# GpSimd input loads split into two-row pieces framed as single packets, with load semaphore counts rescaled

A Trainium2 kernel in Tile, reviewed for correctness before it was run.

## The reference

~~~python
import numpy as np
def setup_inputs():
    batch, heads, seq_q, seq_k = 16, 8, 256, 256
    return {
        "x": np.random.randn(batch, heads, seq_q, seq_k).astype(np.float32),
        "lengths": np.random.randint(seq_k // 2, seq_k, size=batch).astype(np.int32),
    }
def reference(x: np.ndarray, lengths: np.ndarray) -> np.ndarray:
    batch, heads, seq_q, seq_k = x.shape
    result = np.zeros_like(x)
    for b in range(batch):
        length = lengths[b]
        masked = x[b, :, :, :length].copy()
        masked = masked - np.max(masked, axis=-1, keepdims=True)
        exp_masked = np.exp(masked)
        result[b, :, :, :length] = exp_masked / np.sum(exp_masked, axis=-1, keepdims=True)
    return result.astype(np.float32)
import numpy as _np_drawn
_drawn = setup_inputs
def setup_inputs():
    _np_drawn.random.seed(256373062)
    return _drawn()
~~~

## The kernel before

This version passed the check below.

~~~python
from contextlib import ExitStack
import concourse.bass as bass
import concourse.tile as tile
from concourse import bass_utils, mybir
from concourse._compat import with_exitstack
F32 = mybir.dt.float32
BF16 = mybir.dt.bfloat16
I32 = mybir.dt.int32
ALU = mybir.AluOpType
AX = mybir.AxisListType.X
EXP = mybir.ActivationFunctionType.Exp
DVE = mybir.EngineType.DVE
ACT = mybir.EngineType.Activation
POOL = mybir.EngineType.Pool
@with_exitstack
def kernel_body(
    ctx: ExitStack,
    tc: tile.TileContext,
    x: bass.AP,
    lengths: bass.AP,
    out: bass.AP,
):
    nc = tc.nc
    P = nc.NUM_PARTITIONS
    batch, heads, seq_q, seq_k = x.shape
    rows = heads * seq_q
    assert rows % P == 0
    nt = rows // P
    half = nt // 2
    quarter = nt // 4
    lump = quarter
    x_f = x.rearrange("b h q k -> b (h q) k").rearrange("b (p t) k -> b p t k", p=P)
    out_f = out.rearrange("b h q k -> b (h q) k").rearrange("b (p t) k -> b p t k", p=P)
    slots = 8
    ahead = 4
    assert ahead == 4 and slots == 8 and batch == 16
    def batch_of(pos):
        return pos + 1 if pos < ahead - 1 else {ahead - 1: 15, 15: 0}.get(pos, pos)
    widths = list(range(160, 248, 8))
    low = widths[0]
    mid = seq_k // 2
    big = 1.0e30
    def parts(b):
        if b == 0:
            cuts = [0, 2, quarter, half, nt]
        elif b < 8:
            cuts = [0, half, half + quarter, nt]
        elif b < 13 or b == batch - 1:
            cuts = [0, half, nt]
        else:
            cuts = [0, nt]
        return [slice(i, j) for i, j in zip(cuts, cuts[1:])]
    pool = ctx.enter_context(tc.tile_pool(name="all", bufs=1))
    psum = ctx.enter_context(tc.tile_pool(name="psum", bufs=1, space=bass.MemoryType.PSUM))
    xt = pool.tile([P, slots, nt, seq_k], F32, name="xt")
    word64 = pool.tile([1, batch], mybir.dt.int64, name="word64")
    word = word64.bitcast(I32)
    len_b = pool.tile([1, batch], BF16, name="len_b")
    ones = pool.tile([1, P], BF16, name="ones")
    len_f = psum.tile([P, batch], F32, name="len_f")
    len_s = pool.tile([P, batch], F32, name="len_s")
    iota_i = pool.tile([P, seq_k], I32, name="iota_i")
    down = pool.tile([P, seq_k], F32, name="down")
    row_sum = pool.tile([P, slots, nt], F32, name="row_sum")
    inv_sum = pool.tile([P, batch, nt], F32, name="inv_sum")
    warm = pool.tile([P, 1], F32, name="warm")
    seed = pool.tile([1, 2], F32, name="seed")
    sum_low, sum_high = 1.0e-15, 1.0e30
    ones_c = pool.tile([P, 1], BF16, name="ones_c")
    ends = pool.tile([P, 3], F32, name="ends")
    bad = pool.tile([P, 3], BF16, name="bad")
    count = psum.tile([1, 3], F32, name="count")
    redo = pool.tile([1, 1], F32, name="redo")
    redo_bits = redo.bitcast(I32)
    neg_max = pool.tile([P, nt], F32, name="neg_max")
    sum_g = pool.tile([P, nt], F32, name="sum_g")
    inv_g = pool.tile([P, nt], F32, name="inv_g")
    sem = lambda n: ctx.enter_context(nc.semaphore(n))
    late = 13
    s_st = [sem("s_st0"), sem("s_st1")]
    s_late = sem("s_late")
    s_last = sem("s_last")
    n_st = [64 * (len(range(par, late, 2)) + 2) for par in range(2)]
    with tc.tile_critical(no_gpsimd_drain=True):
        s_word = sem("s_word")
        s_ones = sem("s_ones")
        s_lenb = sem("s_lenb")
        s_lenf = sem("s_lenf")
        s_ld = [sem(f"s_ld{k}") for k in range(3)]
        s_sw = [sem("s_sw0"), sem("s_sw1")]
        s_iota = sem("s_iota")
        s_fill = sem("s_fill")
        s_v = sem("s_v")
        s_min = sem("s_min")
        s_lump = sem("s_lump")
        s_exp = [sem("s_exp0"), sem("s_exp1")]
        s_out = sem("s_out")
        s_bad = sem("s_bad")
        s_count = sem("s_count")
        s_redo = sem("s_redo")
        g_ld = sem("g_ld")
        g_v = sem("g_v")
        g_exp = sem("g_exp")
        g_out = sem("g_out")
        g_st = sem("g_st")
        def length(engine, at):
            return nc.values_load(
                at,
                engines=[engine],
                skip_runtime_bounds_check_because="compared with constants, never an address",
            )
        nc.scalar.dma_start(out=word64, in_=lengths[None, :]).then_inc(s_word, 16)
        for h in range(2):
            s = slice(h * half, (h + 1) * half)
            nc.sync.dma_start(out=xt[:, 0, s], in_=x_f[batch_of(0), :, s]).then_inc(s_ld[h], 16)
        for b in range(batch):
            s_b = s_st[b % 2] if b < late else s_late if b < batch - 1 else s_last
            for s in parts(b):
                nc.sync.wait_ge(s_out, 2 * b + (s.stop - 1) // half + 1)
                if b == 0 and s.start == 2:
                    nc.sync.wait_ge(s_min, 3)
                if 2 <= b < late and s.start == 0:
                    nc.sync.wait_ge(s_b, 64 * (b // 2 + 2))
                nc.sync.dma_start(
                    out=out_f[batch_of(b), :, s, :], in_=xt[:, b % slots, s, :]
                ).then_inc(s_b, 16 * (1 if b == 0 else (s.stop - s.start) // quarter))
        for par in range(2):
            nc.sync.wait_ge(s_st[par], n_st[par])
        nc.sync.wait_ge(s_late, 64 * (batch - 1 - late))
        def pick(v, b, slot, par, ws, landed):
            if len(ws) == 1:
                w = ws[0]
                nc.gpsimd.wait_ge(s_sw[par], landed)
                nc.gpsimd.dma_start(
                    out=xt[:, slot, :, :w], in_=x_n[:, b, :, :w]
                ).then_inc(s_sw[par], 16)
                return
            m = (len(ws) - 1) // 2
            with nc.gpsimd.If(v <= ws[m]):
                pick(v, b, slot, par, ws[: m + 1], landed)
            with nc.gpsimd.Else():
                pick(v, b, slot, par, ws[m + 1 :], landed)
        x_n = x_f.rearrange("b p t c -> p b t c")
        x_g = x_f.rearrange("b p t c -> p b (t c)")
        o_g = out_f.rearrange("b p t c -> p b (t c)")
        nc.gpsimd.iota(
            iota_i, pattern=[[1, seq_k]], base=0, channel_multiplier=0
        ).then_inc(s_iota, 1)
        nc.gpsimd.memset(ones, 1.0).then_inc(s_ones, 1)
        nc.gpsimd.memset(ones_c, 1.0).then_inc(s_ones, 1)
        for par in range(2):
            nc.gpsimd.memset(seed[:, par : par + 1], 0.0).then_inc(s_st[par], 128)
        nc.gpsimd.wait_ge(s_v, 2)
        def fill(b):
            nc.gpsimd.memset(xt[:, b, :, low:], 0.0).then_inc(s_fill, 1)
        fill(ahead)
        for b in range(1, ahead):
            nc.gpsimd.dma_start(out=xt[:, b], in_=x_f[batch_of(b)]).then_inc(
                s_sw[b - 1] if b < 3 else s_ld[2], 16
            )
        nc.gpsimd.wait_ge(s_word, 16)
        for b in range(ahead + 1, slots):
            fill(b)
        nc.gpsimd.wait_ge(s_fill, slots - ahead)
        with nc.Fori(16, 16 * (batch // 2 - 1), 16, engines=[POOL]) as landed:
            for par in range(2):
                n = landed // 8 + (ahead - 2 + par)
                b = n % 15 if par == 1 else n
                nc.gpsimd.wait_ge(s_st[par], 4 * landed)
                v_len = length(POOL, word[0:1, bass.ds(2 * b, 1)])
                pick(v_len, bass.ds(b, 1), bass.ds(n % slots, 1), par, widths + [seq_k], landed)
        nc.tensor.wait_ge(s_ones, 2)
        nc.tensor.wait_ge(s_lenb, 1)
        nc.tensor.matmul(len_f, lhsT=ones, rhs=len_b, start=True, stop=True).then_inc(s_lenf, 1)
        nc.tensor.wait_ge(s_bad, 3)
        nc.tensor.matmul(count, lhsT=ones_c, rhs=bad, start=True, stop=True).then_inc(s_count, 1)
        v = 0
        def step(ins):
            nonlocal v
            v += 1
            ins.then_inc(s_v, 1)
        nc.vector.wait_ge(s_iota, 1)
        step(
            nc.vector.tensor_scalar(
                out=down, in0=iota_i, scalar1=0.5, scalar2=-big, op0=ALU.add, op1=ALU.mult
            )
        )
        nc.vector.wait_ge(s_word, 16)
        nc.vector.tensor_copy(out=len_b, in_=word[:, ::2]).then_inc(s_lenb, 1)
        nc.vector.wait_ge(s_lenf, 1)
        step(
            nc.vector.tensor_scalar(
                out=len_s, in0=len_f, scalar1=big, scalar2=None, op0=ALU.mult
            )
        )
        nc.vector.wait_ge(s_v, v)
        def clip(b, s, lo, hi):
            t = xt[:, b % slots, s, lo:hi]
            return nc.vector.scalar_tensor_tensor(
                out=t,
                in0=down[:, None, lo:hi].to_broadcast([P, s.stop - s.start, hi - lo]),
                scalar=len_s[:, batch_of(b) : batch_of(b) + 1],
                in1=t,
                op0=ALU.add,
                op1=ALU.min,
            )
        def mask(b, s):
            if b == 0:
                nc.vector.wait_ge(s_ld[s.start // half], 16)
            elif b == ahead - 1:
                nc.vector.wait_ge(s_ld[2], 16)
            else:
                par = (b - 1 if b < ahead else b) % 2
                nc.vector.wait_ge(s_sw[par], 16 * max(b // 2, 1))
            clip(b, s, mid, seq_k).then_inc(s_min, 1)
        def total(b):
            nc.vector.wait_ge(s_lump, b + 1)
            nc.vector.tensor_reduce(
                out=row_sum[:, b % slots, :lump],
                in_=xt[:, b % slots, :lump, :],
                op=ALU.add,
                axis=AX,
            ).then_inc(s_exp[0], 1)
        def divide(b, h):
            s = slice(h * half, (h + 1) * half)
            nc.vector.wait_ge(s_exp[h], (2 - h) * (b + 1))
            step(nc.vector.reciprocal(out=inv_sum[:, b, s], in_=row_sum[:, b % slots, s]))
            nc.vector.wait_ge(s_v, v)
            t = xt[:, b % slots, s, :]
            nc.vector.tensor_tensor(
                out=t,
                in0=t,
                in1=inv_sum[:, b, s, None].to_broadcast([P, half, seq_k]),
                op=ALU.mult,
            ).then_inc(s_out, 1)
        mask(0, slice(0, half))
        mask(0, slice(half, nt))
        total(0)
        for b in range(batch):
            first = b != 1
            if first:
                divide(b, 0)
            if b + 1 < batch:
                mask(b + 1, slice(0, nt))
            if not first:
                divide(b, 0)
            divide(b, 1)
            if b + 1 < batch:
                total(b + 1)
        invs = inv_sum.rearrange("p b t -> p (b t)")
        checks = (
            (invs, ALU.max, 1.0 / sum_low, ALU.is_gt),
            (invs, ALU.min, 1.0 / sum_high, ALU.is_lt),
            (len_s, ALU.min, mid * big, ALU.is_lt),
        )
        for k, (values, op, _, _) in enumerate(checks):
            step(nc.vector.tensor_reduce(out=ends[:, k : k + 1], in_=values, op=op, axis=AX))
        nc.vector.wait_ge(s_v, v)
        for k, (_, _, edge, op) in enumerate(checks):
            nc.vector.tensor_scalar(
                out=bad[:, k : k + 1],
                in0=ends[:, k : k + 1],
                scalar1=edge,
                scalar2=None,
                op0=op,
            ).then_inc(s_bad, 1)
        nc.vector.wait_ge(s_count, 1)
        nc.vector.tensor_reduce(out=redo, in_=count, op=ALU.add, axis=AX).then_inc(s_redo, 1)
        g_t = xt[:, 0]
        nc.vector.wait_ge(s_redo, 1)
        v_redo = length(DVE, redo_bits[0:1, 0:1])
        with nc.vector.If(v_redo < 1):
            pass
        with nc.vector.Else():
            with nc.Fori(0, batch, 1, engines=[DVE]) as i:
                nc.vector.wait_ge(g_ld, 16 * i + 16)
                nc.vector.scalar_tensor_tensor(
                    out=g_t,
                    in0=down[:, None, :].to_broadcast([P, nt, seq_k]),
                    scalar=len_s[:, bass.ds(i, 1)],
                    in1=g_t,
                    op0=ALU.add,
                    op1=ALU.min,
                ).then_inc(g_v, 1)
                nc.vector.wait_ge(g_v, 3 * i + 1)
                nc.vector.tensor_reduce(
                    out=neg_max, in_=g_t, op=ALU.max, axis=AX, negate=True
                ).then_inc(g_v, 1)
                nc.vector.wait_ge(g_exp, nt * i + nt)
                nc.vector.reciprocal(out=inv_g, in_=sum_g).then_inc(g_v, 1)
                nc.vector.wait_ge(g_v, 3 * i + 3)
                nc.vector.tensor_tensor(
                    out=g_t,
                    in0=g_t,
                    in1=inv_g[:, :, None].to_broadcast([P, nt, seq_k]),
                    op=ALU.mult,
                ).then_inc(g_out, 1)
        nc.scalar.activation(out=warm, in_=nc.const_aps.tensor(0.0, (P, 1), F32), func=EXP)
        with nc.Fori(0, batch // slots, 1, engines=[ACT]) as turn:
            for slot in range(slots):
                for h in range(2):
                    if slot == 0:
                        nc.scalar.wait_ge(s_min, (slots + 1 - h) * turn + (h + 1))
                    elif h == 0:
                        nc.scalar.wait_ge(s_min, slots * turn + (slot + 2))
                    if h == 0:
                        e = xt[:, slot, :lump, :]
                        nc.scalar.activation(out=e, in_=e, func=EXP).then_inc(s_lump, 1)
                    for j in range(h * half + lump * (1 - h), (h + 1) * half):
                        e = xt[:, slot, j, :]
                        ins = nc.scalar.activation(
                            out=e, in_=e, func=EXP, accum_out=row_sum[:, slot, j : j + 1]
                        )
                    ins.then_inc(s_exp[h], 1)
        nc.scalar.wait_ge(s_redo, 1)
        a_redo = length(ACT, redo_bits[0:1, 0:1])
        with nc.scalar.If(a_redo >= 1):
            for par in range(2):
                nc.scalar.wait_ge(s_st[par], n_st[par])
            nc.scalar.wait_ge(s_late, 64 * (batch - 1 - late))
            nc.scalar.wait_ge(s_last, 64)
            with nc.Fori(0, batch, 1, engines=[ACT]) as i:
                nc.scalar.dma_start(out=g_t, in_=x_g[:, bass.ds(i, 1)]).then_inc(g_ld, 16)
                nc.scalar.wait_ge(g_v, 3 * i + 2)
                with nc.Fori(0, nt, 1, engines=[ACT]) as t:
                    e = g_t[:, bass.ds(t, 1), :]
                    nc.scalar.activation(
                        out=e,
                        in_=e,
                        func=EXP,
                        bias=neg_max[:, bass.ds(t, 1)],
                        accum_out=sum_g[:, bass.ds(t, 1)],
                    ).then_inc(g_exp, 1)
                nc.scalar.wait_ge(g_out, i + 1)
                nc.scalar.dma_start(out=o_g[:, bass.ds(i, 1)], in_=g_t).then_inc(g_st, 16)
                nc.scalar.wait_ge(g_st, 16 * i + 16)
    with tc.tile_critical(no_gpsimd_drain=True):
        nc.sync.wait_ge(s_last, 64)
_INS = ['x', 'lengths']
_OUTS = [((16, 8, 256, 256), 'float32')]
def kernel(**inputs):
    import numpy as _np
    import concourse.bacc as _bacc
    import concourse.tile as _tile
    from concourse import mybir as _mybir
    from concourse.bass_utils import run_bass_kernel_spmd as _run
    nc = _bacc.Bacc("TRN2", target_bir_lowering=False, num_devices=1)
    arrays, args = {}, []
    for name in _INS:
        a = _np.ascontiguousarray(inputs[name])
        if a.dtype.kind in "iu":
            a = a.astype(_np.int64)
        arrays[f"in_{name}_dram"] = a
        args.append(nc.dram_tensor(f"in_{name}_dram", a.shape, _mybir.dt.from_np(a.dtype), kind="ExternalInput").ap())
    for i, (shape, dtype) in enumerate(_OUTS):
        dt = _mybir.dt.from_np(_np.dtype(dtype))
        args.append(nc.dram_tensor(f"out_{i}_dram", shape, dt, kind="ExternalOutput").ap())
    with _tile.TileContext(nc) as tc:
        kernel_body(tc, *args)
    r = _run(nc, [arrays], core_ids=[0])
    got = tuple(r.results[0][f"out_{i}_dram"] for i in range(len(_OUTS)))
    return got[0]
~~~

## The change

The loads that GpSimd issues inside its loop are each cut into eight DMAs of two rows per partition, with `single_packet=True`, so that the short runs of a length-trimmed load are framed together. A full-width load stays one DMA because its rows are contiguous, and it adds the whole `16 * pieces` itself. Every batch therefore still adds one fixed amount to its load semaphore. The waits on GpSimd and VectorE are scaled by `pieces` to match.

~~~diff
--- before.py
+++ after.py
@@ -28,8 +28,10 @@
     nt = rows // P
     half = nt // 2
     quarter = nt // 4
     lump = quarter
+    piece = 2
+    pieces = nt // piece
     x_f = x.rearrange("b h q k -> b (h q) k").rearrange("b (p t) k -> b p t k", p=P)
     out_f = out.rearrange("b h q k -> b (h q) k").rearrange("b (p t) k -> b p t k", p=P)
     slots = 8
     ahead = 4
@@ -129,12 +131,19 @@
         nc.sync.wait_ge(s_late, 64 * (batch - 1 - late))
         def pick(v, b, slot, par, ws, landed):
             if len(ws) == 1:
                 w = ws[0]
-                nc.gpsimd.wait_ge(s_sw[par], landed)
-                nc.gpsimd.dma_start(
-                    out=xt[:, slot, :, :w], in_=x_n[:, b, :, :w]
-                ).then_inc(s_sw[par], 16)
+                nc.gpsimd.wait_ge(s_sw[par], landed * pieces)
+                if w == seq_k:
+                    nc.gpsimd.dma_start(
+                        out=xt[:, slot, :, :w], in_=x_n[:, b, :, :w]
+                    ).then_inc(s_sw[par], 16 * pieces)
+                    return
+                for k in range(pieces):
+                    s = slice(k * piece, (k + 1) * piece)
+                    nc.gpsimd.dma_start(
+                        out=xt[:, slot, s, :w], in_=x_n[:, b, s, :w], single_packet=True
+                    ).then_inc(s_sw[par], 16)
                 return
             m = (len(ws) - 1) // 2
             with nc.gpsimd.If(v <= ws[m]):
                 pick(v, b, slot, par, ws[: m + 1], landed)
@@ -155,9 +164,9 @@
             nc.gpsimd.memset(xt[:, b, :, low:], 0.0).then_inc(s_fill, 1)
         fill(ahead)
         for b in range(1, ahead):
             nc.gpsimd.dma_start(out=xt[:, b], in_=x_f[batch_of(b)]).then_inc(
-                s_sw[b - 1] if b < 3 else s_ld[2], 16
+                s_sw[b - 1] if b < 3 else s_ld[2], 16 * pieces
             )
         nc.gpsimd.wait_ge(s_word, 16)
         for b in range(ahead + 1, slots):
             fill(b)
@@ -207,12 +216,12 @@
         def mask(b, s):
             if b == 0:
                 nc.vector.wait_ge(s_ld[s.start // half], 16)
             elif b == ahead - 1:
-                nc.vector.wait_ge(s_ld[2], 16)
+                nc.vector.wait_ge(s_ld[2], 16 * pieces)
             else:
                 par = (b - 1 if b < ahead else b) % 2
-                nc.vector.wait_ge(s_sw[par], 16 * max(b // 2, 1))
+                nc.vector.wait_ge(s_sw[par], 16 * pieces * max(b // 2, 1))
             clip(b, s, mid, seq_k).then_inc(s_min, 1)
         def total(b):
             nc.vector.wait_ge(s_lump, b + 1)
             nc.vector.tensor_reduce(
~~~

## The check

The check is the build for the chip, then a run in the instruction-level simulator with its race detector on. The run must end, and the outputs must be finite and agree with the reference within bounds. The ways it can end:

A. it passes
B. a data race: two accesses to the same memory (SBUF, PSUM or DRAM) that nothing orders, a PSUM bank conflict among them
C. a semaphore race: a wait that different increments can meet, or an increment or clear that is not ordered with a wait and can change what the wait sees
D. deadlock or hang: instructions wait on each other for ever, whether the build finds the cycle, the simulator stops, or the run times out
E. NaN or inf turns up in an output or on the way
F. wrong values: finite, but they differ from the reference by more than the check allows
G. a read of memory that was never written or still holds another tile's data, or an access out of bounds
H. the build refuses the kernel: no space, an operand or instruction that the hardware rules do not allow, or a check of the builder such as low-precision accumulation
I. the chip stops the program with an error

## The review, before the run

With `rows = 2048`, `nt = 16`, so `piece = 2` and `pieces = 8`. The slices 0:2 through 14:16 cover all 16 rows once.

**Counts on `s_sw`.** The preloads of positions 1 and 2 now add 16 * 8 = 128 to `s_sw[0]` and `s_sw[1]`. Each trip adds 8 * 16 = 128 in a trimmed leaf, or 128 at once in the `w == seq_k` leaf.
- The loop runs `landed` = 16, 32, ..., 96. The GpSimd wait `landed * pieces` is 128, 256, ..., 768, exactly the total of all earlier loads of that parity.
- The VectorE wait `16 * pieces * max(b // 2, 1)` gives 128 for b = 1 and 2, 256 for b = 4 and 5, and 896 for b = 14 and 15.
- The final total is 128 + 6 * 128 = 896 on each parity, so no wait starves.

**Position 3.** Its preload adds 128 to `s_ld[2]`, and `mask` waits for `16 * pieces` = 128. `s_ld[0]` and `s_ld[1]` still carry 16 each from SyncE, and their wait of 16 is unchanged.

**Several DMAs in flight on one semaphore.** Eight pieces now share `s_sw[par]`. No threshold lies inside a group; every wait is a multiple of 128. The next group is issued only after `wait_ge(s_sw[par], landed * pieces)`, so increments of a later batch cannot fill in for a missing piece. The output stores already used this pattern on `s_st`, with several unwaited parts and a wait only on their sum.

**Large increment on one DMA.** The Trainium skill's DMA page says that Pool adds the excess over 16 for a software-generated DMA. The remaining 16 still come from the data engines, so reaching the full multiple of 128 still means the data landed. The earlier version used 64 on SyncE DMAs and 128 on a memset. An increment of 128 on a GpSimd DMA is new, but nothing shown forbids it.

**Slot reuse in `xt`.** The wait `wait_ge(s_st[par], 4 * landed)` still precedes all eight pieces. At `landed = 48` (position 8, slot 0) it needs 192: the 128 seed plus 64 from position 0's stores. The pieces write disjoint rows. VectorE touches the slot only after the full count.

**Uninitialised bytes.** The narrowest load is 160 columns, and `fill` zeroes `low:` in slots 4 to 7. GpSimd waits for `s_fill` before the loop. Slots 0 to 3 were loaded whole. On reuse, columns past `w` hold older finite results, which `clip` covers. Nothing here moved.

**Shapes.** Both sides are `[128, 1, 2, w]`. The outermost dimension is 128, so all 16 DMA engines take part. Each gets 8 partitions * 2 rows = 16 runs of 640 to 960 bytes. Even if each run were cut in two, that is 32 plus the semaphore descriptor, below the 64-descriptor packet ceiling in the skill's DMA page.

**Expressions in branches.** `landed * pieces` is lowered inside an If leaf. Address expressions such as `bass.ds(n % slots, 1)` were already lowered there, and `4 * landed` was already a wait value. Each trimmed leaf now has eight register-addressed DMAs, but each address is used once, so register pressure should not build up.

**Deadlock.** In its loop GpSimd waits on its own earlier loads and on stores from SyncE. The dependency graph is the same as before, with scaled numbers.

**Numerics.** Masking, exponentials, sums, division and the redo path are unchanged, and the same bytes arrive in the same places.

The place that deserves least trust is `single_packet=True` on a register-addressed `nc.gpsimd.dma_start`, together with the increment `16 * pieces` on a GpSimd DMA. A builder rule against either would stop the build. The sizes chosen stay well inside the known limits.

Chances: A 0.83, B 0.02, C 0.03, D 0.02, E 0.005, F 0.01, G 0.01, H 0.07, I 0.005.

Forecast: A

## The result

The version passed the check. It also gave the right result on a Trainium2 chip.

## Which parts matter

Each of these was run through the same check:

- the change without its part at lines 133 to 136 (from `nc.gpsimd.wait_ge(s_sw[par], landed)`) of the kernel before: failed with a semaphore race ("SemaphoreRace: Pool (I-1345) waits for semaphore $111 s_sw0 >= 16, which can be met part-way through Pool (I-186) (incremented it to 128): on hardware the wait may pass before all of it has landed.")
- the change without its part at lines 211 to 214 (from `nc.vector.wait_ge(s_ld[2], 16)`) of the kernel before: failed with a semaphore race ("SemaphoreRace: DVE (I-572) waits for semaphore $111 s_sw0 >= 16, which can be met part-way through Pool (I-186) (incremented it to 128): on hardware the wait may pass before all of it has landed.")

## Why

The change rests on one invariant: every batch loaded through `s_sw[par]` adds 128 to it in all, and every wait on that semaphore is a multiple of 128. With `rows = 2048` and `nt = 16`, `pieces` is 8, so a group of eight DMAs of 16 and one DMA of `16 * pieces` weigh the same.

**The wait on GpSimd.** `nc.gpsimd.wait_ge(s_sw[par], landed * pieces)` asks for 128, 256, ..., 768 over the six trips, with `landed` from 16 to 96. At each trip that is exactly the preload plus all earlier groups of that parity.

The wait also keeps groups apart. Position 6's pieces are issued only after `s_sw[0]` has reached 256, which needs all of position 4's pieces. VectorE's wait of 256 for position 4 therefore cannot be met by increments of position 6 standing in for a missing piece.

The run without this part decides what the scaling is worth. There Pool waits for `s_sw0 >= 16`. By `landed`, that value belongs to the first trip with `par = 0`. In that variant the only increment of 128 on `s_sw0` is the preload of position 1, which goes to `s_sw[b - 1]`. The threshold lies inside that increment, and the detector reported a semaphore race.

That run also restored the single load of 16 per leaf. Such a load would leave VectorE's wait of 256 for position 4 short. The reported race came first, so this second consequence was not run.

**The waits on VectorE.** `nc.vector.wait_ge(s_sw[par], 16 * pieces * max(b // 2, 1))` asks for 128 at positions 1 and 2, 256 at 4 and 5, and 896 at 14 and 15. The final total is 128 + 6 * 128 = 896 on each parity, so the last waits are met exactly.

The run without this part failed the same way: DVE waited for `s_sw0 >= 16`, a value only position 1 gives, against the increment to 128. `clip` could then have read rows still in flight. The same part also scales the wait on `s_ld[2]` for position 3; the report names only `s_sw0`, so that line was not tested by itself.

**The preloads.** They now add `16 * pieces`. Left at 16 with the other parts in place, VectorE's wait of 128 for position 1 would have nothing to complete it. GpSimd's first wait on the same semaphore, which stands before the next load that adds to it, also asks for 128, and the semaphore would stay at 16. By the counts that is a hang; not run.

**The full-width leaf.** Its single DMA adds `16 * pieces`. With a plain 16, a group taking this leaf would add too little, and the next wait on that parity would never be met; not run.

**Slots and coverage.** `nc.gpsimd.wait_ge(s_st[par], 4 * landed)` still stands before `pick`, hence before all eight pieces. The slices 0:2 to 14:16 are disjoint and cover all 16 rows. A `pieces` that is too small would leave rows unloaded; not run.

**Not settled.** No run removes `single_packet=True` alone, so its effect on speed or behaviour is not shown. The build accepted it. Which width leaves the drawn lengths take was not counted, so the full-width leaf may or may not have been executed.

## On a chip

A simulator pass leaves open how the Pool's excess of 112 on a 128 increment is timed against the data on real engines, and how a single-packet DMA is drained; the Trainium skill's page "DMA: Bandwidth & Descriptors" says Pool adds the excess over 16 and gives a packet ceiling of 64 descriptors. The version also gave the right result on a Trainium2 chip, which is consistent with both points but does not exclude a rare timing.

## The review in hindsight

The review was right, and the deciding step was "No threshold lies inside a group; every wait is a multiple of 128." The two runs with a part left out break exactly that property, one on Pool and one on DVE, and both fail with a threshold of 16 inside an increment to 128.

The companion step, that the next group is issued only after the full earlier count, closed the case of several DMAs in flight on one semaphore. The review gave its largest doubt, 0.07, to a builder rule against `single_packet=True` or the large increment. The build accepted both.

One small gap: the review did not say what leaving out the scaling on only one engine would do, which is where the runs show the change to be fragile.

## What to carry to other kernels

When splitting a load or growing its completion increment changes the total it adds to its semaphore, rescale every wait on that semaphore that counts it, on every engine, in the same edit. A wait whose value falls inside one DMA's increment can pass before the data has landed, even if the old value used to be exact; the race detector reported it in both runs here. Check that each wait on that semaphore equals the sum of whole groups, that all branches add the same amount, and that a later group cannot be issued before the earlier one is complete, unless there is a wait only on their sum.
